# A change to a kernel

A Trainium2 kernel in raw Bass for eight cores. Each change is traced through the code before it is run; then its result is given, and at the end why.

## The inputs

From the reference program:

~~~python
D_MODEL = 1024
BATCH = 8
SEQ = 2048
DEPTH = 4
DEC_BATCH = 128
DEC_SEQ = 1
PAST_LEN = 16384
W_A = D_MODEL
W_B = D_MODEL
W_C = 2 * D_MODEL
POOL_WINDOWS = (2, 4, 8, 16)
POOL_GROUPS = 4
POOL_GW = W_A // POOL_GROUPS
POOL_CTX = 15
SGU_GROUPS = 4
SGU_GW = W_B // SGU_GROUPS
CHUNK = 128
CONV_WIDTH = 3
CONV_CTX = CONV_WIDTH - 1
N_MEM = 256
XA_HEADS = 4
XA_HD = D_MODEL // XA_HEADS
EPS = 1e-6
def setup_inputs(seed: int = 0) -> dict:
    key = jax.random.key(seed)
    ks = jax.random.split(key, 26)
    n_even = (DEPTH + 1) // 2
    n_odd = DEPTH // 2
    def nrm(k, shape, scale=1.0):
        return jax.random.normal(k, shape, jnp.float32) * scale
    return {
        "x_prompt": nrm(ks[0], (BATCH, SEQ, D_MODEL)),
        "x_sample": nrm(ks[1], (DEC_BATCH, DEC_SEQ, D_MODEL)),
        "mem_prompt": nrm(ks[2], (BATCH, N_MEM, D_MODEL)),
        "state_pool": nrm(ks[3], (n_even, DEC_BATCH, POOL_CTX, W_A)),
        "state_conv": nrm(ks[4], (n_odd, DEC_BATCH, CONV_CTX, W_C)),
        "cache_mem_k": nrm(ks[5], (DEPTH, DEC_BATCH, N_MEM, XA_HEADS, XA_HD)),
        "cache_mem_v": nrm(ks[6], (DEPTH, DEC_BATCH, N_MEM, XA_HEADS, XA_HD)),
        "norm_mix_g": 1.0 + nrm(ks[7], (DEPTH, D_MODEL), 0.05),
        "norm_xattn_g": 1.0 + nrm(ks[8], (DEPTH, D_MODEL), 0.05),
        "norm_mem_g": 1.0 + nrm(ks[9], (DEPTH, D_MODEL), 0.05),
        "w_in_ab": nrm(ks[10], (n_even, D_MODEL, 2 * W_A + 3 * W_B), D_MODEL ** -0.5),
        "pool_maps": nrm(ks[11], (n_even, POOL_GROUPS, POOL_GW, POOL_GW), POOL_GW ** -0.5),
        "pool_scale": 0.5 + nrm(ks[12], (n_even, W_A), 0.05),
        "sgu_w": nrm(ks[13], (n_even, SGU_GROUPS, CHUNK, CHUNK), CHUNK ** -0.5),
        "sgu_b": 1.0 + nrm(ks[14], (n_even, SGU_GROUPS, CHUNK), 0.1),
        "sgu_g": 1.0 + nrm(ks[15], (n_even, W_B), 0.05),
        "w_out_ab": nrm(ks[16], (n_even, W_A + W_B, D_MODEL), (W_A + W_B) ** -0.5),
        "w_in_c": nrm(ks[17], (n_odd, D_MODEL, 4 * W_C), D_MODEL ** -0.5),
        "conv_w": nrm(ks[18], (n_odd, CONV_WIDTH, W_C), CONV_WIDTH ** -0.5),
        "w_out_c": nrm(ks[19], (n_odd, W_C, D_MODEL), W_C ** -0.5),
        "w_q": nrm(ks[20], (DEPTH, D_MODEL, D_MODEL), D_MODEL ** -0.5),
        "w_k": nrm(ks[21], (DEPTH, D_MODEL, D_MODEL), D_MODEL ** -0.5),
        "w_v": nrm(ks[22], (DEPTH, D_MODEL, D_MODEL), D_MODEL ** -0.5),
        "w_o": nrm(ks[23], (DEPTH, D_MODEL, D_MODEL), D_MODEL ** -0.5),
        "norm_final_g": 1.0 + nrm(ks[24], (D_MODEL,), 0.05),
    }
~~~

## The kernel

This version passes the check below. Parts that the changes do not touch are left out, as marked.

~~~python
from contextlib import ExitStack
import numpy as np
import concourse.bass as bass
import concourse.mybir as mybir
from concourse.bass_utils import run_bass_kernel_spmd
F32 = mybir.dt.float32
BF16 = mybir.dt.bfloat16
I32 = mybir.dt.int32
AF = mybir.ActivationFunctionType
ALU = mybir.AluOpType
AX = mybir.AxisListType
NCORES = 8
D = 1024
SEQ = 2048
NS = 16
NT = SEQ + NS
DEPTH = 4
EPS = 1e-6
BLK = [(0, 512), (512, 512), (1024, 512), (1536, 512), (2048, NS)]
MBLK = [(0, 416), (416, 416), (832, 416), (1248, 416), (1664, 400)]
POOL_W = (2, 4, 8, 16)
NW = 6
NKV = 6
class Tally:
    def __init__(self, sem, step=1):
        self.sem, self.step = sem, step
        self.count, self.now, self.known = 0, {}, None
    def inc(self, *key):
        self.count += self.step
        self.now[key] = self.count
        return self.sem, self.step
    def at(self, *key):
        return self.sem, (1 if self.known is None else self.known[key])
    def settle(self):
        self.known, self.now, self.count = self.now, {}, 0
class Dry:
    def __getattr__(self, name):
        return self.call
    def call(self, *args, **kw):
        return self
def weight_order():
    cols = lambda name, i, r0, c0: (name, i, r0, 8, c0, 256)
    for i in range(DEPTH):
        j = i // 2
        if i % 2 == 0:
            kv = lambda q: (cols("w_k", i, 0, q * 256), cols("w_v", i, 0, q * 256))
            for g in (3, 2, 1, 0):
# ... lines 48 to 50 left out
                yield cols("w_in_ab", j, 0, D + g * 256)
            yield from kv(0)
            yield "pool_maps", 4 * j, 0, 2, 0, 256
            yield from kv(1)
            for q in range(4):
                yield cols("w_out_ab", j, 0, q * 256)
            for q in range(4):
                yield cols("w_in_ab", j, 0, 3 * D + q * 256)
            yield from kv(2)
            yield from kv(3)
            for q in range(4):
                yield cols("w_in_ab", j, 0, 4 * D + q * 256)
                yield cols("w_in_ab", j, 0, 2 * D + q * 256)
            for q in range(4):
# ... lines 65 to 78 left out
W_ORDER = list(weight_order())
def build_program():
    nc = bass.Bass("TRN2", target_bir_lowering=False)
    def din(name, shape):
        return nc.dram_tensor(name, list(shape), F32, kind="ExternalInput").ap()
    def dout(name, shape):
        return nc.dram_tensor(name, list(shape), F32, kind="ExternalOutput").ap()
# ... lines 86 to 98 left out
    with ExitStack() as st:
        def sb(name, shape, dt):
            return st.enter_context(nc.sbuf_tensor(name, list(shape), dt))
        def tally(name, step=1):
            t = Tally(st.enter_context(nc.semaphore(name)), step)
            tallies.append(t)
            return t
        tallies = []
        MM = tally("mm_done")
        AC = tally("act_done")
        DV = tally("dve_done")
        PO = tally("pool_done")
        WL = [tally("w_slot%d" % s, 16) for s in range(NW)]
        KL = [tally("kv_slot%d" % s, 16) for s in range(NKV)]
        XL = [tally("x_load%d" % s, 16) for s in range(5)]
        GL = tally("gains_load", 16)
        ML = tally("mem_load", 16)
        MC = [tally("mem_chunk%d" % s, 16) for s in range(4)]
        TL = tally("sgu_w_load", 16)
        CL = tally("sgu_w00_load", 16)
        SL = tally("sgu_g_load", 16)
        BL = tally("sgu_b_load", 16)
        PL = tally("state_load", 16)
        CP = tally("state_copied", 16)
        STO = tally("store_small", 16)
        STK = [tally("store_kv%d" % s, 16) for s in range(4)]
        STY = [tally("store_y%d" % s, 16) for s in range(2)]
        XP = sb("XP", [128, 8, NT], F32)
        H = sb("H", [128, 8, NT], BF16)
        YA = sb("YA", [128, 8, NT], BF16)
        WB = sb("WB", [128, NW, 2048], BF16)
        TT = sb("TT", [128, 3, 2080], F32)
        TB = sb("TB", [128, 2, NT], BF16)
        KT = sb("KT", [128, 8, 256], BF16)
        VM = sb("VM", [128, 2, 1024], BF16)
        GV = sb("GV", [128, 216], F32)
        RS = sb("RS", [128, 512], F32)
        RSS = sb("RSS", [128, NS], F32)
        RSM = sb("RSM", [128, 256], F32)
# ... lines 138 to 140 left out
        INVT = sb("INVT", [128, 4, 16], F32)
        IOT = sb("IOT", [128, 16], I32)
        WT = sb("WT", [128, 2, 4, 128], BF16)
        WSC = sb("WSC", [16, 8], F32)
        DG = sb("DG", [16, 8, 16], BF16)
        XAS = sb("XAS", [128, 8, NS], F32)
        XAL = sb("XAL", [128, 8, 15], F32)
        CSUM = sb("CSUM", [128, 8, NS], F32)
        SM1 = sb("SM1", [128, 16], F32)
        SM2 = sb("SM2", [128, 16], F32)
        SCX = sb("SCX", [128, 16, 2, NS], F32)
        CXL = sb("CXL", [128, 2, 16], F32)
        CXS = sb("CXS", [128, 16, NS], F32)
        ES = sb("ES", [128, 2, 64], BF16)
        MX = sb("MX", [128, 2, 4], F32)
        DEN = sb("DEN", [128, 2, 4], F32)
        MX64 = sb("MX64", [64, 1], F32)
        DEN64 = sb("DEN64", [64, 1], F32)
        VST = sb("VST", [128, 2], F32)
        EPSC = sb("EPSC", [128, 1], F32)
        PSA = st.enter_context(nc.psum_tensor("PSA", [128, 8, 512], F32))
        T0, T1, T2 = TT[:, 0, :], TT[:, 1, :], TT[:, 2, :]
        BUF = [T0, T1, T2]
        GVT = TT[:, 1, 0:1024]
        BS8 = TT[:, 1, 1024:2048].rearrange("p (c t) -> p c t", c=8)
        YAf = YA[:].rearrange("p a b -> p (a b)").bitcast(F32)
        MEMT = YAf[:, 0:2048].rearrange("p (k m) -> p k m", k=8)
        MSQ = YA[:].rearrange("p a b -> p (a b)")[:, 4096:6144].rearrange("p (k m) -> p k m", k=8)
        WST = YAf[:, 3072:4096].rearrange("p (j g t) -> p j g t", j=2, g=4)
        SPT = T2[:, 0:1920].rearrange("p (c s r) -> p c s r", c=8, s=NS)
        NSV = T0[0:16, 1040:2064]
        SCXf = SCX[:].rearrange("p f r s -> p (f r s)")
        SS, E64, P64 = SCXf[:, 0:128], SCXf[0:64, 128:384], SCXf[0:64, 384:512].bitcast(BF16)
        JK = TT[:, 0, :].bitcast(BF16)[:, 2080:3104].rearrange("p (a b) -> p a b", a=2)
        EE = TB[:, 0, 0:2048].rearrange("p (u k m) -> p u k m", u=2, k=4)
        PT = TB[:, 1, 0:2048].rearrange("p (u a t) -> p u a t", u=2, a=2)
        KV = [TT[:, k // 2, :].bitcast(BF16)[:, (k % 2) * 2048:(k % 2) * 2048 + 2048] for k in range(NKV)]
        def pool_order():
            return [6, 7, 4, 5, 2, 3, 0, 1]
        def keys(n):
            return KV[n % NKV].rearrange("p (c m) -> p c m", c=8)
        def values(n):
            return KV[n % NKV].rearrange("p (a c) -> p a c", a=2)
        def mnt(i):
            flat = TB[:, 0, 0:2048] if i % 2 else TT[:, 2, :].bitcast(BF16)[:, 0:2048]
            return flat.rearrange("p (k m) -> p k m", k=8)
        def mslot(i, n):
            row = TB[:, 1, :].bitcast(F32) if i % 2 else T2[:, 1024:2048]
            return row[:, (n % 4) * 256:(n % 4) * 256 + 256]
        def gcol(c):
            return GV[:, c:c + 1]
        def two(x):
            return x.rearrange("p (a b) -> p a b", a=2)
        def e1_cfg(ti):
            t0, m = (ti * 128, 128) if ti < 16 else (2048, NS)
            par = ti % 2
            return t0, m, par, ((4, 5) if par == 0 else (0, 1)), ((6, 7) if par == 0 else (2, 3))
        def unit(u):
            return (u // 4, u % 4) if u < 8 else (2 + u % 2, (u - 8) // 2)
        def beside(u):
            h, b = unit(u + 4)
            return [(2 * h + dcc, b) for dcc in range(2)]
        def values_of(u):
            return {12: range(0, 4), 13: range(4, 6), 14: range(6, 9), 15: range(9, 11), 17: (11,), 18: (12,),
                    20: (13,), 21: (14,), 23: (15,)}.get(u, ())
        GRP = {}
        WUSE = {}
        def tensor_engine(pe):
# ... lines 209 to 211 left out
            def own(b, t, *key):
                if b in held:
                    pe.wait_ge(*held[b][0].at(*held[b][1]))
                held[b] = (t, key)
            def acc(t, *key):
                b = ring["b"] % ring["n"]
                if b == ring["kept"]:
                    b = (b + 1) % ring["n"]
                ring["b"] = (b + 1) % ring["n"]
                own(b, t, *key)
                return b
            def weights(*src):
                n = wn["n"]
                wn["n"] += 1
                assert W_ORDER[n] == src
                a, c = src[3], src[5]
                pe.wait_ge(*WL[n % NW].at(n))
                return n, WB[:, n % NW, 0:a * c].rearrange("p (a b) -> p a b", a=a)
            def wcols(wd, r0, nk, c0, ncol):
                return weights(*wd, r0, nk, c0, ncol)
            def proj(w, col0, nk, src, t, name, blks=range(5), fresh=None, table=BLK, order=None,
                     gate=None):
                n, wv = w
# ... lines 235 to 249 left out
            def sums(nn, bi, b=None):
                t0, m = BLK[bi]
                if b is None:
                    b = acc(AC, "ln", nn, bi)
                else:
                    own(b, AC, "ln", nn, bi)
                GRP["ss", nn, bi] = b
                pe.wait_ge(*AC.at("sq", nn, bi))
                for kc in range(8):
                    ins = pe.matmul(PSA[:, b, 0:m], lhsT=onesb[:], rhs=H[:, kc, t0:t0 + m],
                                    start=(kc == 0), stop=(kc == 7))
                ins.then_inc(*MM.inc("ss", nn, bi))
            def out_proj(wd, r0, name, order, early):
                for pr in range(4):
                    w = wcols(wd, r0, 8, pr * 256, 256)
                    for jj in range(2):
                        first = pr == 0 and jj == 0
                        if first:
                            pe.wait_ge(*DV.at(*early))
                        proj(w, jj * 128, 8, YA, DV, ("x", *name, pr * 2 + jj), table=MBLK,
                             order=order if first else None, gate=DV.at("y", *name) if first else None)
            def out_group(name, nn, bi, fc, w, bs, early=None):
                wn, wv = w
                if early:
# ... lines 274 to 291 left out
            def out_blocks(wd, r0, name, nn, early):
                w = []
                bs = None
                for bi in range(4):
                    if bi == 3:
                        bs = acc(DV, "xs", *name)
                        GRP["xs", *name] = bs
                        ring["kept"] = bs
                    for fc in range(8):
                        if bi == 0 and fc % 2 == 0:
                            w.append(wcols(wd, r0, 8, fc * 128, 256))
                        out_group(name, nn, bi, fc, w[fc // 2], bs, early if bi == 0 and fc == 0 else None)
            def memory_sums():
                b = acc(AC, "mln")
                GRP["mss"] = b
                pe.wait_ge(*AC.at("msq"))
                for kc in range(8):
                    ins = pe.matmul(PSA[:, b, 0:256], lhsT=onesb[:], rhs=MSQ[:, kc, :], start=(kc == 0), stop=(kc == 7))
                ins.then_inc(*MM.inc("mss"))
            def memory_kv(i, q):
                MN = mnt(i)
                if i % 2 == 0 and q >= 2:
                    ring["b"] = 0 if q == 2 else 6
                n, wv = wcols(("w_k", i), 0, 8, q * 256, 256)
                if q == 0:
                    pe.wait_ge(*DV.at("mnt", i, 7))
                for jj in range(2):
                    b = acc(AC, "kv", i, q * 4 + jj)
                    GRP["kv", i, q * 4 + jj] = b
                    for kc in range(8):
                        ins = pe.matmul(PSA[:, b, 0:256], lhsT=wv[:, kc, jj * 128:(jj + 1) * 128], rhs=MN[:, kc, :],
                                        start=(kc == 0), stop=(kc == 7))
                    ins.then_inc(*MM.inc("kv", i, q * 4 + jj))
                WUSE[n] = ("kv", i, q * 4 + 1)
                n, wv = wcols(("w_v", i), 0, 8, q * 256, 256)
                for a in range(2):
                    b = acc(AC, "kv", i, q * 4 + 2 + a)
                    GRP["kv", i, q * 4 + 2 + a] = b
                    for kc in range(8):
                        ins = pe.matmul(PSA[:, b, 0:256], lhsT=MN[:, kc, a * 128:(a + 1) * 128], rhs=wv[:, kc, :],
                                        start=(kc == 0), stop=(kc == 7))
                    ins.then_inc(*MM.inc("kv", i, q * 4 + 2 + a))
                WUSE[n] = ("kv", i, q * 4 + 3)
            def even_layer(i):
                j = i // 2
                wab = ("w_in_ab", j)
                def grouped(g):
                    pm = weights("pool_maps", 4 * j + g, 0, 2, 0, 256)
                    pe.wait_ge(*DV.at("pooled", j, g * 2 + 1))
                    for jj in range(2):
                        proj(pm, jj * 128, 2, TB, DV, ("ya", j, g * 2 + jj), table=MBLK)
# ... lines 343 to 366 left out
                        memory_sums()
                memory_kv(i, 0)
                grouped(0)
                memory_kv(i, 1)
                out_proj(("w_out_ab", j), 0, (i, 0), [2, 3, 4, 5, 6, 7, 0, 1], ("ya", j, 3, 4))
                wvs = [wcols(wab, 0, 8, 3 * D + q * 256, 256) for q in range(4)]
                def v_tile(ti):
                    t0, m, par, vb, mb = e1_cfg(ti)
                    for b in vb:
                        own(b, DV, *(("nsv", j) if ti == 16 else ("vn", j, ti)))
                    for q in range(4):
                        for kc in range(8):
                            ins = pe.matmul(PSA[0:m, vb[q // 2], (q % 2) * 256:(q % 2) * 256 + 256],
                                            lhsT=H[:, kc, t0:t0 + m], rhs=wvs[q][1][:, kc, :],
                                            start=(kc == 0), stop=(kc == 7))
                    ins.then_inc(*MM.inc("v", j, ti))
                    for q in range(4):
                        WUSE[wvs[q][0]] = ("v", j, ti)
                def mix_tile(ti):
                    t0, m, par, vb, mb = e1_cfg(ti)
                    vn = TB[0:m, par, 0:1024]
                    if ti == 0:
                        pe.wait_ge(*PO.at("wt"))
                    if ti == 16:
                        own(mb[0], DV, "mixs", j, 7)
                        pe.wait_ge(*DV.at("dg"))
                        pe.wait_ge(*DV.at("vn", j, ti))
                        for cc in range(8):
                            ins = pe.matmul(PSA[:, mb[0], cc * 16:(cc + 1) * 16], lhsT=vn[:, cc * 128:(cc + 1) * 128],
                                            rhs=DG[:, j * 4 + cc // 2, :], start=True, stop=True)
                    else:
                        for b in mb:
                            own(b, DV, "mix", j, ti)
                        pe.wait_ge(*DV.at("vn", j, ti))
                        for cc in range(8):
                            ins = pe.matmul(PSA[:, mb[cc // 4], (cc % 4) * 128:(cc % 4) * 128 + 128],
                                            lhsT=vn[:, cc * 128:(cc + 1) * 128], rhs=WT[:, j, cc // 2, :],
                                            start=True, stop=True)
                    ins.then_inc(*MM.inc("mix", j, ti))
                v_tile(0)
                memory_kv(i, 2)
                for ti in range(1, 17):
                    v_tile(ti)
                    mix_tile(ti - 1)
                memory_kv(i, 3)
                mix_tile(16)
                for pr in range(4):
                    wg = wcols(wab, 0, 8, 4 * D + pr * 256, 256)
# ... lines 415 to 458 left out
                def queries(dc, bi):
                    proj(wq[dc // 2], (dc % 2) * 128, 8, H, AC, ("q", i, dc), [bi], nn if dc == 0 else None)
# ... lines 461 to 473 left out
                def turn(u):
                    b = acc(AC, "pt", i, u)
                    GRP["t", i, u] = b
                    pe.wait_ge(*DV.at("en", i, u))
                    for k in range(4):
                        for mt in range(2):
                            ins = pe.transpose(out=PSA[:, b, :].bitcast(BF16)[:, mt * 512 + k * 128:mt * 512 + k * 128 + 128],
                                               in_=EE[:, u % 2, k, mt * 128:(mt + 1) * 128], identity=identb[:])
                    ins.then_inc(*MM.inc("t", i, u))
                def mixed(u):
                    h = unit(u)[0]
                    pe.wait_ge(*AC.at("pt", i, u))
                    for dcc in range(2):
                        b = acc(DV, "o", i, u, dcc)
                        GRP["pv", i, u, dcc] = b
                        for mt in range(2):
                            ins = pe.matmul(PSA[:, b, :], lhsT=VM[:, mt, (2 * h + dcc) * 128:(2 * h + dcc + 1) * 128],
                                            rhs=PT[:, u % 2, mt, :], start=(mt == 0), stop=(mt == 1))
                        ins.then_inc(*MM.inc("pv", i, u, dcc))
                def sample_scores(s):
                    n = i * 32 + s
                    pe.wait_ge(*KL[n % NKV].at(n))
                    kt = keys(n)
                    for mt in range(2):
                        for h in range(4):
                            c = mt * 64 + s * 4 + h
                            for dcc in range(2):
                                ins = pe.matmul(PSA[:, 7, c:c + 1], lhsT=kt[:, 2 * h + dcc, mt * 128:(mt + 1) * 128],
                                                rhs=YA[:, 2 * h + dcc, 2048 + s:2049 + s],
                                                start=(dcc == 0), stop=(dcc == 1))
                    ins.then_inc(*MM.inc("kv_use", n))
# ... lines 505 to 591 left out
            def final():
                sums(8, 3)
                sums(8, 4)
            pe.wait_ge(*PO.at("identb"))
            for i in range(DEPTH):
                if i % 2 == 0:
# ... lines 598 to 602 left out
        def scalar_engine(act):
            def rstd(nn, bi):
                rs, n = (RSS[:], NS) if bi == 4 else (RS[:], 512)
                act.wait_ge(*MM.at("ss", nn, bi))
                if 0 < bi < 4:
                    act.wait_ge(*DV.at("h", nn, bi - 1, 7))
                act.activation(out=rs, in_=PSA[:, GRP["ss", nn, bi], 0:n], func=AF.Ln, bias=EPSC[:, 0:1],
                               scale=1.0 / D).then_inc(*AC.inc("ln", nn, bi))
                act.wait_ge(*AC.at("ln", nn, bi))
                act.activation(out=rs, in_=rs, func=AF.Exp, scale=-0.5).then_inc(*AC.inc("rs", nn, bi))
            def square(nn, bi, fc):
                t0, n = BLK[bi]
                act.activation(out=H[:, fc, t0:t0 + n], in_=XP[:, fc, t0:t0 + n],
                               func=AF.Square).then_inc(*AC.inc("sq", nn, bi, fc))
                if fc == 7:
                    AC.now["sq", nn, bi] = AC.count
            def out_group(name, nn, bi, fc):
                act.wait_ge(*DV.at("x", *name, fc, bi))
                square(nn, bi, fc)
                if fc == 1 and bi:
                    rstd(nn, bi - 1)
            def out_last(name, nn):
                act.wait_ge(*DV.at("xs", *name))
                act.activation(out=H[:, :, 2048:2064], in_=XP[:, :, 2048:2064],
                               func=AF.Square).then_inc(*AC.inc("sq", nn, 4))
                rstd(nn, 3)
                rstd(nn, 4)
            def out_blocks(name, nn):
                for bi in range(4):
                    for fc in range(8):
                        out_group(name, nn, bi, fc)
                out_last(name, nn)
            def memory_sums():
                act.wait_ge(*ML.at(0))
                act.activation(out=MSQ, in_=MEMT, func=AF.Square).then_inc(*AC.inc("msq"))
                act.wait_ge(*MM.at("mss"))
                act.activation(out=RSM[:], in_=PSA[:, GRP["mss"], 0:256], func=AF.Ln, bias=EPSC[:, 0:1],
                               scale=1.0 / D).then_inc(*AC.inc("mln"))
                act.wait_ge(*AC.at("mln"))
                act.activation(out=RSM[:], in_=RSM[:], func=AF.Exp, scale=-0.5).then_inc(*AC.inc("mrs"))
            def memory_kv(i, q):
                for k in range(4):
                    n = q * 4 + k
                    b = GRP["kv", i, n]
                    act.wait_ge(*MM.at("kv", i, n))
                    if q:
                        act.wait_ge(*STK[n % 4].at(i, n - 4))
                        act.wait_ge(*DV.at("kvc", i, n - 4))
                    act.activation(out=mslot(i, n), in_=PSA[:, b, 0:256], func=AF.Copy).then_inc(*AC.inc("kv", i, n))
            def even_layer(i):
                j = i // 2
# ... lines 654 to 667 left out
                def gates(cc, bi):
                    t0, n = MBLK[bi]
                    b = GRP[("ga", j, cc), bi]
                    act.wait_ge(*MM.at("ga", j, cc, bi))
                    act.activation(out=YA[:, cc, t0:t0 + n], in_=PSA[:, b, 0:n],
                                   func=AF.Silu).then_inc(*AC.inc("ga", j, cc, bi))
                def first_norm(bi):
                    act.wait_ge(*XL[bi].at(0))
                    for fc in range(8):
                        square(0, bi, fc)
                    rstd(0, bi)
# ... lines 679 to 681 left out
                for k, cc in enumerate(pool_order()):
                    if k:
# ... lines 684 to 686 left out
                        if i == 0 and k == 2:
                            act.wait_ge(*PO.at("wt"))
                        for bi in range(5):
                            gates(cc, bi)
                        if i == 0 and k == 1:
                            memory_sums()
                        if k == 7:
                            memory_kv(i, 0)
                            memory_kv(i, 1)
                        continue
                    for bi in range(5):
                        if i == 0 and bi < 4:
# ... lines 699 to 701 left out
                for ti in range(17):
# ... lines 703 to 710 left out
                                   scale=1.0 / D).then_inc(*AC.inc("vln", j, ti))
                    act.wait_ge(*AC.at("vln", j, ti))
                    act.activation(out=vst, in_=vst, func=AF.Exp, scale=-0.5).then_inc(*AC.inc("vrs", j, ti))
                    if ti in (0, 16):
                        memory_kv(i, 2 if ti == 0 else 3)
                for pr in range(4):
                    for jj in range(2):
                        cc = pr * 2 + jj
# ... lines 719 to 759 left out
            def attention(i):
                nxt = 2 * i + 2
                def queries(dc, bi):
                    t0, n = BLK[bi]
                    b = GRP[("q", i, dc), bi]
                    act.wait_ge(*MM.at("q", i, dc, bi))
                    act.activation(out=YA[:, dc, t0:t0 + n], in_=PSA[:, b, 0:n], func=AF.Copy,
                                   scale=-0.0625).then_inc(*AC.inc("q", i, dc, bi))
                def exps(u):
                    if u >= 2:
                        act.wait_ge(*MM.at("t", i, u - 2))
                    for k in range(4):
                        b = GRP["s", i, u, k // 2]
                        act.wait_ge(*DV.at("mx", i, u, k // 2))
                        act.activation(out=EE[:, u % 2, k, :], in_=PSA[:, b, (k % 2) * 256:(k % 2) * 256 + 256],
                                       func=AF.Exp, scale=-1.0, bias=MX[:, u % 2, k:k + 1],
                                       accum_out=DEN[:, u % 2, k:k + 1]).then_inc(*AC.inc("ex", i, u, k))
                def turned(u):
                    b = GRP["t", i, u]
                    act.wait_ge(*MM.at("t", i, u))
                    if u >= 2:
                        act.wait_ge(*MM.at("pv", i, u - 2, 1))
                    act.activation(out=PT[:, u % 2], in_=two(PSA[:, b, :].bitcast(BF16)),
                                   func=AF.Copy).then_inc(*AC.inc("pt", i, u))
# ... lines 784 to 816 left out
                out_last((i, 2), nxt)
            act.wait_ge(*PO.at("epsc"))
            for i in range(DEPTH):
                if i % 2 == 0:
# ... lines 821 to 824 left out
        def vector_engine(dve):
            def gain_base(nn):
                return 112 if nn == 8 else (nn // 2) * 8 + (nn % 2) * 32
            def normed(nn, bi, kc0, kc1):
                t0, n = BLK[bi]
                rs = RSS[:] if bi == 4 else RS[:]
                if kc0 == 0:
                    dve.wait_ge(*AC.at("rs", nn, bi))
                for kc in range(kc0, kc1):
                    out = XP[:, kc, t0:t0 + n] if nn == 8 else H[:, kc, t0:t0 + n]
                    dve.scalar_tensor_tensor(out=out, in0=XP[:, kc, t0:t0 + n], scalar=gcol(gain_base(nn) + kc),
                                             in1=rs, op0=ALU.mult, op1=ALU.mult).then_inc(*DV.inc("h", nn, bi, kc))
            def out_group(name, nn, bi, fc):
                t0, n = BLK[bi]
                b = GRP[("x", *name, fc), bi]
                dve.wait_ge(*MM.at("x", *name, fc, bi))
                dve.tensor_tensor(out=XP[:, fc, t0:t0 + n], in0=PSA[:, b, 0:n], in1=XP[:, fc, t0:t0 + n],
                                  op=ALU.add).then_inc(*DV.inc("x", *name, fc, bi))
                if 2 <= fc <= 5 and bi:
                    normed(nn, bi - 1, 2 * fc - 4, 2 * fc - 2)
            def out_last(name, nn):
                dve.wait_ge(*MM.at("xs", *name))
                dve.tensor_tensor(out=XP[:, :, 2048:2064],
                                  in0=PSA[:, GRP["xs", *name], 0:128].rearrange("p (c s) -> p c s", c=8),
                                  in1=XP[:, :, 2048:2064], op=ALU.add).then_inc(*DV.inc("xs", *name))
                normed(nn, 3, 0, 8)
                normed(nn, 4, 0, 8)
            def out_blocks(name, nn):
                for bi in range(4):
                    for fc in range(8):
                        out_group(name, nn, bi, fc)
                out_last(name, nn)
            def residual(name):
                for fc in range(8):
                    for bi, (t0, n) in enumerate(MBLK):
                        b = GRP[("x", *name, fc), bi]
                        dve.wait_ge(*MM.at("x", *name, fc, bi))
                        dve.tensor_tensor(out=XP[:, fc, t0:t0 + n], in0=PSA[:, b, 0:n], in1=XP[:, fc, t0:t0 + n],
                                          op=ALU.add).then_inc(*DV.inc("x", *name, fc, bi))
            def setup():
                dve.wait_ge(*PO.at("iota"))
                dve.tensor_copy(out=SM1[:], in_=IOT[:]).then_inc(*DV.inc("iot"))
                dve.wait_ge(*DV.at("iot"))
# ... lines 868 to 878 left out
                dve.wait_ge(*CL.at(0))
                dve.wait_ge(*PO.at("ident"))
                for g in range(8):
                    ins = dve.tensor_scalar(out=DG[:, g, :], in0=ident[0:16, 0:16], scalar1=WSC[:, g:g + 1],
                                            scalar2=None, op0=ALU.mult)
                ins.then_inc(*DV.inc("dg"))
            def memory_norm(i, k0=0, k1=8):
                MN = mnt(i)
                if i == 0:
                    dve.wait_ge(*AC.at("mrs"))
                for kc in range(k0, k1):
                    dve.wait_ge(*MC[kc % 4].at(i, kc))
                    dve.scalar_tensor_tensor(out=MN[:, kc, :], in0=mslot(i, kc), scalar=gcol(64 + i * 8 + kc),
                                             in1=RSM[:], op0=ALU.mult, op1=ALU.mult).then_inc(*DV.inc("mnt", i, kc))
            def memory_kv(i, q):
                for k in range(4):
                    n = q * 4 + k
                    out = KT[:, q * 2 + k, :] if k < 2 else VM[:, k - 2, q * 256:(q + 1) * 256]
                    dve.wait_ge(*AC.at("kv", i, n))
                    dve.tensor_copy(out=out, in_=mslot(i, n)).then_inc(*DV.inc("kvc", i, n))
            def even_layer(i):
                j = i // 2
                def pooled(cc):
# ... lines 902 to 905 left out
                    while sh < w:
                        dve.tensor_tensor(out=BUF[nxt][:, 16:2064], in0=BUF[cur][:, 16:2064],
                                          in1=BUF[cur][:, 16 - sh:2064 - sh],
                                          op=ALU.add).then_inc(*DV.inc("psum", j, cc, sh))
                        dve.wait_ge(*DV.at("psum", j, cc, sh))
                        cur = nxt
                        nxt = 2 if cur == 1 else 1
                        sh *= 2
                    S = BUF[cur]
# ... lines 915 to 923 left out
                    dve.tensor_tensor(out=SM2[:], in0=CSUM[:, cc, :], in1=XAS[:, cc, :],
                                      op=ALU.add).then_inc(*DV.inc("sm", j, cc))
                    dve.wait_ge(*DV.at("sm", j, cc))
                    dve.tensor_tensor(out=TB[:, jj, 0:16], in0=SM1[:], in1=T0[:, 16:32], op=ALU.subtract)
                    dve.scalar_tensor_tensor(out=TB[:, jj, 2048:2064], in0=SM2[:], scalar=1.0 / w,
                                             in1=XAS[:, cc, :], op0=ALU.mult,
                                             op1=ALU.subtract).then_inc(*DV.inc("pooled", j, cc))
                def grouped(g):
                    for jj in range(2):
                        cc = g * 2 + jj
                        for bi, (t0, n) in enumerate(MBLK):
                            b = GRP[("ya", j, cc), bi]
                            dve.wait_ge(*MM.at("ya", j, cc, bi))
                            dve.wait_ge(*AC.at("ga", j, cc, bi))
                            dve.scalar_tensor_tensor(out=YA[:, cc, t0:t0 + n], in0=PSA[:, b, 0:n],
                                                     scalar=gcol(96 + j * 8 + cc), in1=YA[:, cc, t0:t0 + n],
                                                     op0=ALU.mult, op1=ALU.mult).then_inc(*DV.inc("ya", j, cc, bi))
# ... lines 941 to 946 left out
                for cc in range(8):
                    w = POOL_W[cc // 2]
                    dve.tensor_reduce(out=CSUM[:, cc, :], in_=SPT[:, cc, :, 16 - w:15], axis=AX.X,
                                      op=ALU.add).then_inc(*DV.inc("csum", j, cc))
                dve.wait_ge(*DV.at("csum", j, 7))
                dve.memset(T2[:, 0:16], 0.0).then_inc(*DV.inc("t2zero", j))
# ... lines 953 to 961 left out
                    if g == 1:
                        memory_norm(i, 0, 4)
                DV.now["y", i, 0] = DV.count
                memory_kv(i, 1)
                residual((i, 0))
                def v_norm(ti):
                    t0, m, par, vb, mb = e1_cfg(ti)
                    vps, vst = PSA[0:m, vb[0]:vb[0] + 2, :], VST[0:m, par:par + 1]
                    dve.wait_ge(*AC.at("vrs", j, ti))
                    if ti >= 2:
                        dve.wait_ge(*MM.at("mix", j, ti - 2))
                    if ti == 0:
                        dve.wait_ge(*SL.at(j))
                    dve.scalar_tensor_tensor(out=two(TB[0:m, par, 0:1024]), in0=vps, scalar=vst, in1=two(GVT[0:m, :]),
                                             op0=ALU.mult, op1=ALU.mult).then_inc(*DV.inc("vn", j, ti))
                    if ti == 16:
                        dve.scalar_tensor_tensor(out=two(NSV), in0=vps, scalar=vst, in1=two(GVT[0:16, :]),
                                                 op0=ALU.mult, op1=ALU.mult).then_inc(*DV.inc("nsv", j))
                def v_mix(ti):
                    t0, m, par, vb, mb = e1_cfg(ti)
                    dve.wait_ge(*MM.at("mix", j, ti))
                    if ti == 0:
                        dve.wait_ge(*BL.at(j))
                    if ti < 16:
                        dve.tensor_tensor(out=YA[:, :, t0:t0 + 128],
                                          in0=PSA[:, mb[0]:mb[0] + 2, :].rearrange("p a (c t) -> p (a c) t", c=4),
                                          in1=BS8, op=ALU.add).then_inc(*DV.inc("mix", j, ti))
                        return
                    for cc in range(8):
                        ins = dve.tensor_scalar(out=YA[:, cc, 2048:2064], in0=PSA[:, mb[0], cc * 16:(cc + 1) * 16],
                                                scalar1=BS8[:, cc, 0:1], scalar2=None, op0=ALU.add)
                    ins.then_inc(*DV.inc("mixs", j, 7))
                v_norm(0)
                memory_kv(i, 2)
                for ti in range(1, 17):
                    v_norm(ti)
                    v_mix(ti - 1)
                memory_kv(i, 3)
                v_mix(16)
                for pr in range(4):
                    for jj in range(2):
# ... lines 1003 to 1016 left out
            def odd_layer(i):
# ... lines 1018 to 1023 left out
                for fc in range(16):
# ... lines 1025 to 1035 left out
                    dve.scalar_tensor_tensor(out=T2[:, 16:2064], in0=T1[:, 15:2063], scalar=gcol(cw + 16),
                                             in1=T2[:, 16:2064], op0=ALU.mult,
                                             op1=ALU.add).then_inc(*DV.inc("conv1", j, fc))
                    dve.wait_ge(*DV.at("cs0", j, fc))
                    dve.scalar_tensor_tensor(out=T2[:, 2064:2080], in0=SCX[:, fc, 1, :], scalar=gcol(cw + 16),
                                             in1=T2[:, 2064:2080], op0=ALU.mult,
                                             op1=ALU.add).then_inc(*DV.inc("cs1", j, fc))
                    dve.wait_ge(*DV.at("cs1", j, fc))
                    dve.scalar_tensor_tensor(out=T2[:, 16:2080], in0=T1[:, 16:2080], scalar=gcol(cw + 32),
                                             in1=T2[:, 16:2080], op0=ALU.mult,
                                             op1=ALU.add).then_inc(*DV.inc("conv2", j, fc))
                    dve.wait_ge(*DV.at("conv2", j, fc))
                    for bi, (t0, n) in enumerate(MBLK):
# ... lines 1049 to 1070 left out
                def lowest(u):
                    for tp in range(2):
                        b = GRP["s", i, u, tp]
                        dve.wait_ge(*MM.at("s", i, u, tp))
                        dve.tensor_reduce(out=MX[:, u % 2, 2 * tp:2 * tp + 2], in_=two(PSA[:, b, :]), axis=AX.X,
                                          op=ALU.min).then_inc(*DV.inc("mx", i, u, tp))
                def weigh(u):
                    dve.wait_ge(*AC.at("ex", i, u, 3))
                    dve.reciprocal(out=DEN[:, u % 2, :], in_=DEN[:, u % 2, :]).then_inc(*DV.inc("rd", i, u))
                    dve.wait_ge(*DV.at("rd", i, u))
                    for k in range(4):
                        ins = dve.tensor_scalar(out=EE[:, u % 2, k, :], in0=EE[:, u % 2, k, :],
                                                scalar1=DEN[:, u % 2, k:k + 1], scalar2=None, op0=ALU.mult)
                    ins.then_inc(*DV.inc("en", i, u))
                def mixed(u):
                    h, bi = unit(u)
                    t0 = BLK[bi][0]
                    for dcc in range(2):
                        b = GRP["pv", i, u, dcc]
                        dve.wait_ge(*MM.at("pv", i, u, dcc))
                        dve.tensor_copy(out=YA[:, 2 * h + dcc, t0:t0 + 512],
                                        in_=PSA[:, b, :]).then_inc(*DV.inc("o", i, u, dcc))
# ... lines 1093 to 1134 left out
        def gpsimd_engine(pool):
            wn = {"n": 0}
            def weights(count):
                for _ in range(count):
                    n = wn["n"]
                    wn["n"] += 1
                    a, c = W_ORDER[n][3], W_ORDER[n][5]
                    if n >= NW:
                        pool.wait_ge(*MM.at(*WUSE[n - NW]))
                    pool.dma_start(out=WB[:, n % NW, 0:a * c], in_=wst_d[n][:, 0:a * c]).then_inc(*WL[n % NW].inc(n))
            def cache(i, first, last):
                for k in range(first, last):
                    n = i * 32 + k
                    if k < NKV:
                        if k == 0 and i % 2:
                            pool.wait_ge(*DV.at("odd", i // 2, 15))
                        elif k == 0:
                            pool.wait_ge(*DV.at("mixs", i // 2, 7))
                            pool.wait_ge(*STO.at("nsv", i // 2))
                            for m in range(4):
                                pool.wait_ge(*STK[m].at(i, 12 + m))
                    else:
                        pool.wait_ge(*MM.at("kv_use", n - NKV))
                    if k < 16:
                        pool.dma_start(out=keys(n), in_=ckt_d[i, k]).then_inc(*KL[n % NKV].inc(n))
                    else:
                        pool.dma_start(out=values(n), in_=cv_d[i, k - 16]).then_inc(*KL[n % NKV].inc(n))
            pool.memset(onesb[:], 1.0).then_inc(*PO.inc("onesb"))
            pool.memset(EPSC[:], EPS).then_inc(*PO.inc("epsc"))
            weights(4)
            pool.memset(ident[:], 1.0).then_inc(*PO.inc("onesf"))
            pool.wait_ge(*PO.at("onesf"))
            pool.affine_select(out=ident[:], in_=ident[:], pattern=[[-1, 128]], compare_op=ALU.is_equal, fill=0.0,
                               base=0, channel_multiplier=1).then_inc(*PO.inc("ident"))
            pool.iota(IOT[:], pattern=[[1, 16]], base=1, channel_multiplier=0).then_inc(*PO.inc("iota"))
            pool.affine_select(out=identb[:], in_=onesb[:], pattern=[[-1, 128]], compare_op=ALU.is_equal, fill=0.0,
                               base=0, channel_multiplier=1).then_inc(*PO.inc("identb"))
            weights(2)
            pool.wait_ge(*TL.at(0))
            for j in range(2):
                ins = pool.affine_select(out=WT[:, j], in_=WST[:, j], pattern=[[0, 4], [1, 128]], compare_op=ALU.is_ge,
                                         fill=0.0, base=0, channel_multiplier=-1)
            ins.then_inc(*PO.inc("wt"))
            for i in range(DEPTH):
                if i % 2 == 0:
                    weights(32 - 6)
                    cache(i, 0, 6)
                    weights(8 + 4)
                else:
                    weights(48 - 6)
                    weights(2)
                    cache(i, 0, 6)
                    weights(2)
                cache(i, 6, 16)
                weights(2)
                cache(i, 16, 22)
                weights(2)
                cache(i, 22, 32)
                if i + 1 < DEPTH:
                    weights(6)
        def sync_engine(sp):
            def memory_load(i):
                for kc in range(8):
                    if kc >= 4:
                        sp.wait_ge(*DV.at("mnt", i, kc - 4))
                    sp.dma_start(out=mslot(i, kc), in_=memt_d[:, kc, :]).then_inc(*MC[kc % 4].inc(i, kc))
            def memory_store(i, n0=0, n1=16):
                for n in range(n0, n1):
                    q, k = n // 4, n % 4
                    sp.wait_ge(*AC.at("kv", i, n))
                    if k < 2:
                        sp.dma_start(out=nmk_d[i][:, q * 2 + k, :], in_=mslot(i, n)).then_inc(*STK[k].inc(i, n))
                    else:
                        sp.dma_start(out=nmv_d[i, k - 2][:, q * 256:(q + 1) * 256],
                                     in_=mslot(i, n)).then_inc(*STK[k].inc(i, n))
            sp.dma_start(out=GV[:], in_=gains_d).then_inc(*GL.inc(0))
            sp.dma_start(out=WSC[:], in_=sgu00_d.partition_broadcast(16)).then_inc(*CL.inc(0))
            for bi in range(5):
                t0, n = BLK[bi]
                sp.dma_start(out=XP[:, :, t0:t0 + n], in_=xt_d[:, :, t0:t0 + n]).then_inc(*XL[bi].inc(0))
            for i in range(DEPTH):
                j = i // 2
# ... lines 1217 to 1238 left out
                    sp.dma_start(out=nsv_d[j], in_=NSV).then_inc(*STO.inc("nsv", j))
                    memory_store(i, 12, 16)
                else:
                    sp.dma_start(out=SCX[:], in_=sconvt_d[j]).then_inc(*PL.inc(i))
                    sp.wait_ge(*MM.at("pv", i - 1, 15, 1))
                    memory_load(i)
                    sp.dma_start(out=nch_d[j], in_=sconv_d[j][:, 1, :]).then_inc(*CP.inc(i))
# ... lines 1246 to 1273 left out
_CACHE = {}
def kernel(**inputs):
# ... lines 1276 to 1279 left out
    I = {k: np.asarray(v) for k, v in inputs.items()}
# ... lines 1281 to 1310 left out
    R = res.results
# ... lines 1312 to 1325 left out
~~~

## The check

Each version is built for the chip and then run in the instruction-level simulator with its race detector on. The run must end, and the outputs must be finite and agree with the reference within bounds. A version can fail by a data race, a semaphore race, a deadlock, NaN or inf, wrong values, a read of memory that it has not written, or a refusal by the build. The simulator fills memory that was never written with NaN and refuses most reads of bytes that still belong to an earlier tile.

## Change 1, to the kernel above

~~~diff
--- before.py
+++ after.py
@@ -51,13 +51,12 @@
                 yield cols("w_in_ab", j, 0, D + g * 256)
             yield from kv(0)
             yield "pool_maps", 4 * j, 0, 2, 0, 256
-            yield from kv(1)
             for q in range(4):
                 yield cols("w_out_ab", j, 0, q * 256)
             for q in range(4):
                 yield cols("w_in_ab", j, 0, 3 * D + q * 256)
-            yield from kv(2)
-            yield from kv(3)
+            for q in range(1, 4):
+                yield from kv(q)
             for q in range(4):
                 yield cols("w_in_ab", j, 0, 4 * D + q * 256)
                 yield cols("w_in_ab", j, 0, 2 * D + q * 256)
@@ -170,6 +169,7 @@
         SPT = T2[:, 0:1920].rearrange("p (c s r) -> p c s r", c=8, s=NS)
         NSV = T0[0:16, 1040:2064]
         SCXf = SCX[:].rearrange("p f r s -> p (f r s)")
+        SQA = SCXf[:, 0:512]
         SS, E64, P64 = SCXf[:, 0:128], SCXf[0:64, 128:384], SCXf[0:64, 384:512].bitcast(BF16)
         JK = TT[:, 0, :].bitcast(BF16)[:, 2080:3104].rearrange("p (a b) -> p a b", a=2)
         EE = TB[:, 0, 0:2048].rearrange("p (u k m) -> p u k m", u=2, k=4)
@@ -254,8 +254,14 @@
                 else:
                     own(b, AC, "ln", nn, bi)
                 GRP["ss", nn, bi] = b
-                pe.wait_ge(*AC.at("sq", nn, bi))
-                for kc in range(8):
+                if nn:
+                    pe.wait_ge(*AC.at("sq", nn, bi))
+                added = nn and bi < 4
+                if added:
+                    pe.wait_ge(*PO.at("added", nn, bi))
+                for kc in (0, 1, 6, 7) if added else range(8):
+                    if nn == 0:
+                        pe.wait_ge(*AC.at("sq", nn, bi, kc))
                     ins = pe.matmul(PSA[:, b, 0:m], lhsT=onesb[:], rhs=H[:, kc, t0:t0 + m],
                                     start=(kc == 0), stop=(kc == 7))
                 ins.then_inc(*MM.inc("ss", nn, bi))
@@ -310,8 +316,8 @@
                 ins.then_inc(*MM.inc("mss"))
             def memory_kv(i, q):
                 MN = mnt(i)
-                if i % 2 == 0 and q >= 2:
-                    ring["b"] = 0 if q == 2 else 6
+                if i % 2 == 0 and q:
+                    ring["b"] = 0 if q == 1 else 6
                 n, wv = wcols(("w_k", i), 0, 8, q * 256, 256)
                 if q == 0:
                     pe.wait_ge(*DV.at("mnt", i, 7))
@@ -367,7 +373,6 @@
                         memory_sums()
                 memory_kv(i, 0)
                 grouped(0)
-                memory_kv(i, 1)
                 out_proj(("w_out_ab", j), 0, (i, 0), [2, 3, 4, 5, 6, 7, 0, 1], ("ya", j, 3, 4))
                 wvs = [wcols(wab, 0, 8, 3 * D + q * 256, 256) for q in range(4)]
                 def v_tile(ti):
@@ -404,10 +409,12 @@
                                             start=True, stop=True)
                     ins.then_inc(*MM.inc("mix", j, ti))
                 v_tile(0)
-                memory_kv(i, 2)
+                memory_kv(i, 1)
                 for ti in range(1, 17):
                     v_tile(ti)
                     mix_tile(ti - 1)
+                    if ti == 8:
+                        memory_kv(i, 2)
                 memory_kv(i, 3)
                 mix_tile(16)
                 for pr in range(4):
@@ -692,7 +699,6 @@
                             memory_sums()
                         if k == 7:
                             memory_kv(i, 0)
-                            memory_kv(i, 1)
                         continue
                     for bi in range(5):
                         if i == 0 and bi < 4:
@@ -711,8 +717,8 @@
                                    scale=1.0 / D).then_inc(*AC.inc("vln", j, ti))
                     act.wait_ge(*AC.at("vln", j, ti))
                     act.activation(out=vst, in_=vst, func=AF.Exp, scale=-0.5).then_inc(*AC.inc("vrs", j, ti))
-                    if ti in (0, 16):
-                        memory_kv(i, 2 if ti == 0 else 3)
+                    if ti in (0, 8, 16):
+                        memory_kv(i, 1 + ti // 8)
                 for pr in range(4):
                     for jj in range(2):
                         cc = pr * 2 + jj
@@ -962,7 +968,6 @@
                     if g == 1:
                         memory_norm(i, 0, 4)
                 DV.now["y", i, 0] = DV.count
-                memory_kv(i, 1)
                 residual((i, 0))
                 def v_norm(ti):
                     t0, m, par, vb, mb = e1_cfg(ti)
@@ -992,10 +997,12 @@
                                                 scalar1=BS8[:, cc, 0:1], scalar2=None, op0=ALU.add)
                     ins.then_inc(*DV.inc("mixs", j, 7))
                 v_norm(0)
-                memory_kv(i, 2)
+                memory_kv(i, 1)
                 for ti in range(1, 17):
                     v_norm(ti)
                     v_mix(ti - 1)
+                    if ti == 8:
+                        memory_kv(i, 2)
                 memory_kv(i, 3)
                 v_mix(16)
                 for pr in range(4):
@@ -1159,9 +1166,25 @@
                         pool.dma_start(out=keys(n), in_=ckt_d[i, k]).then_inc(*KL[n % NKV].inc(n))
                     else:
                         pool.dma_start(out=values(n), in_=cv_d[i, k - 16]).then_inc(*KL[n % NKV].inc(n))
+            def add(nn, bi, part=(0, 1)):
+                t0, n = BLK[bi]
+                hi, lo = H[:, 0, t0:t0 + n], H[:, 1, t0:t0 + n]
+                for fc in ((1, 2, 3), (4, 5))[part[0]] if len(part) == 1 else (1, 2, 3, 4, 5):
+                    pool.wait_ge(*AC.at("sq", nn, bi, fc))
+                    if fc > 1:
+                        pool.wait_ge(*PO.at("add", nn, bi, fc - 1))
+                    elif bi:
+                        pool.wait_ge(*PO.at("added", nn, bi - 1))
+                    pool.tensor_tensor(out=SQA, in0=hi if fc == 1 else SQA, in1=H[:, fc, t0:t0 + n],
+                                       op=ALU.add).then_inc(*PO.inc("add", nn, bi, fc))
+                if 1 in part:
+                    pool.wait_ge(*PO.at("add", nn, bi, 5))
+                    pool.tensor_copy(out=hi, in_=SQA).then_inc(*PO.inc("high", nn, bi))
+                    pool.wait_ge(*PO.at("high", nn, bi))
+                    pool.tensor_tensor(out=lo, in0=SQA, in1=hi, op=ALU.subtract).then_inc(*PO.inc("added", nn, bi))
             pool.memset(onesb[:], 1.0).then_inc(*PO.inc("onesb"))
             pool.memset(EPSC[:], EPS).then_inc(*PO.inc("epsc"))
-            weights(4)
+            weights(1)
             pool.memset(ident[:], 1.0).then_inc(*PO.inc("onesf"))
             pool.wait_ge(*PO.at("onesf"))
             pool.affine_select(out=ident[:], in_=ident[:], pattern=[[-1, 128]], compare_op=ALU.is_equal, fill=0.0,
@@ -1169,29 +1192,51 @@
             pool.iota(IOT[:], pattern=[[1, 16]], base=1, channel_multiplier=0).then_inc(*PO.inc("iota"))
             pool.affine_select(out=identb[:], in_=onesb[:], pattern=[[-1, 128]], compare_op=ALU.is_equal, fill=0.0,
                                base=0, channel_multiplier=1).then_inc(*PO.inc("identb"))
-            weights(2)
+            pool.wait_ge(*XL[0].at(0))
+            weights(1)
+            pool.wait_ge(*XL[2].at(0))
+            weights(1)
+            pool.wait_ge(*XL[4].at(0))
+            weights(3)
             pool.wait_ge(*TL.at(0))
             for j in range(2):
                 ins = pool.affine_select(out=WT[:, j], in_=WST[:, j], pattern=[[0, 4], [1, 128]], compare_op=ALU.is_ge,
                                          fill=0.0, base=0, channel_multiplier=-1)
             ins.then_inc(*PO.inc("wt"))
             for i in range(DEPTH):
+                nn, nxt = 2 * i + 1, 2 * i + 2
                 if i % 2 == 0:
                     weights(32 - 6)
                     cache(i, 0, 6)
-                    weights(8 + 4)
+                    weights(10)
                 else:
-                    weights(48 - 6)
-                    weights(2)
+                    weights(48 - 4)
                     cache(i, 0, 6)
-                    weights(2)
+                for bi in range(3):
+                    add(nn, bi)
+                weights(1)
+                add(nn, 3)
+                weights(1)
                 cache(i, 6, 16)
                 weights(2)
                 cache(i, 16, 22)
                 weights(2)
-                cache(i, 22, 32)
                 if i + 1 < DEPTH:
-                    weights(6)
+                    weights(2)
+                add(nxt, 0, (0,))
+                cache(i, 22, 26)
+                add(nxt, 0, (1,))
+                cache(i, 26, 28)
+                add(nxt, 1, (0,))
+                cache(i, 28, 31)
+                add(nxt, 1, (1,))
+                cache(i, 31, 32)
+                add(nxt, 2)
+                if i + 1 < DEPTH:
+                    weights(1)
+                add(nxt, 3)
+                if i + 1 < DEPTH:
+                    weights(3)
         def sync_engine(sp):
             def memory_load(i):
                 for kc in range(8):
@@ -1239,6 +1284,7 @@
                     sp.dma_start(out=nsv_d[j], in_=NSV).then_inc(*STO.inc("nsv", j))
                     memory_store(i, 12, 16)
                 else:
+                    sp.wait_ge(*PO.at("added", 2 * i, 3))
                     sp.dma_start(out=SCX[:], in_=sconvt_d[j]).then_inc(*PL.inc(i))
                     sp.wait_ge(*MM.at("pv", i - 1, 15, 1))
                     memory_load(i)
~~~

### Trace

1. Hunks in the diff's order.
 - `weight_order`: `kv(1)` leaves its place before the first `w_out_ab`; `kv(1)`, `kv(2)`, `kv(3)` now follow the four `w_in_ab` columns at `3 * D`. This touches W_ORDER indices and the slots of WB.
 - `SQA = SCXf[:, 0:512]`: a new F32 alias over all of SCX, hence over SS, E64 and P64.
 - PE `sums`: for nn 0 it waits per kc; for other nn with bi < 4 it waits on PO "added" and reads kc 0, 1, 6, 7.
 - PE `memory_kv`: ring start 0 for q 1, and 6 for q 2 and 3.
 - PE `even_layer`: `memory_kv(i, 1)` moves after `v_tile(0)`, `memory_kv(i, 2)` into the loop at ti 8.
 - ACT and DVE: the same moves.
 - Pool: new `add` (SQA, H columns 0 and 1), weight batches regrouped, waits on XL at the start.
 - SP: the SCX load of an odd layer waits on PO "added", 2*i, 3.

2. Weight totals. An even layer holds 20 w_in_ab, 4 pool_maps, 8 w_out_ab, 8 w_k/w_v, 4 w_q and 4 w_o blocks, 48 in all. The pool's new even batches are 26 + 10 + 1 + 1 + 2 + 2 + 2 + 1 + 3 = 48. The odd ones are 44 + 1 + 1 + 2 + 2 + 2 + 1 + 3 = 56, against 32 + 8 + 8 + 4 + 4 = 56. The start issues 1 + 1 + 1 + 3 = 6, as `32 - 6` needs. The counts agree.

3. Does the PE ask for the weights in the new order? In `even_layer` it runs `memory_kv(i, 0)`, `grouped(0)`, `out_proj`, then `wvs = [wcols(wab, 0, 8, 3 * D + q * 256, 256) for q in range(4)]`, then kv 1, 2, 3. That matches the new order, so `assert W_ORDER[n] == src` holds here.

4. Indices for layer 0, counted back from 48. w_o is 44 to 47, w_q 40 to 43, the second half of w_out_ab 36 to 39, and the `4 * D`/`2 * D` pairs 28 to 35. Before these stand kv(1) at 22, 23, kv(2) at 24, 25 and kv(3) at 26, 27. The four wvs are 18 to 21. Lines 65 to 78 are partly hidden, but the relative distance needs only printed lines: wvs start at n, kv(1) is n+4 and n+5, kv(2) is n+6 and n+7.

5. Slots. `WB[:, n % NW, ...]` with NW = 6 puts 18 to 21 in slots 0 to 3, kv(1) in 4 and 5, kv(2) in 0 and 1. Question: can 24 be loaded into slot 0 while weight 18 is still needed?
 The pool runs `if n >= NW: pool.wait_ge(*MM.at(*WUSE[n - NW]))`, so for n = 24 it waits on the use of 18.
 `v_tile` sets, on every call, `WUSE[wvs[q][0]] = ("v", j, ti)`. After the trace through ti = 16 the entry for 18 is ("v", 0, 16). The pool therefore waits for the MM increment of `v_tile(16)`.

6. The PE side at the same time. First trips: `v_tile(0)`; `memory_kv(0, 1)` on weights 22, 23. Those need the uses of 16 and 17 (the first `out_proj`), so they arrive. ti 1 to 7: `v_tile(ti)`, `mix_tile(ti - 1)`. Trip ti = 8: `v_tile(8)`, `mix_tile(7)`, then `if ti == 8: memory_kv(i, 2)`.
 Its first act is `wcols(("w_k", i), 0, 8, q * 256, 256)`, which executes `pe.wait_ge(*WL[n % NW].at(n))` with n = 24. WL[0] gets its increment for 24 only from the pool's DMA, which stands behind the wait on ("v", 0, 16).
 `v_tile(16)` is issued on the PE after this wait. The PE waits for the pool, the pool for the PE.

7. Can another instruction meet either wait? WL[0] is incremented only by `weights` on the pool, and MM only by PE matmuls in program order; MM's count at ("v", 0, 16) exceeds everything issued up to ti = 8. The pool's index 24 lies inside its first `weights(32 - 6)` batch (6 to 31), and the pool queue has no path past the wait. The old order placed kv(2) at n+4, n+5 and needed kv(3), at n+6, only after `v_tile(16)`, so the same slot rule was satisfied there. The cycle is closed in the new code.

8. Banks of the moved blocks. q 1 starts at bank 0 after `v_tile(0)` on 4, 5 and takes 0 to 3, if `kept` does not shift it. q 2 starts at 6 and takes 6, 7, 0, 1, whose holders are mix 6 and vn 7. `own` waits on both, and DVE reaches both before ti 8 ends. These close by `own`.

9. mslot reuse: ACT for q > 0 waits `STK[n % 4].at(i, n - 4)` and `DV.at("kvc", i, n - 4)`. Both name the earlier occupant, so the overwrite is guarded. The SP store order in lines 1217 to 1238 is hidden and stays undecided.

10. `add`. SQA holds 512 F32 per partition, equal to 16·2·16 of SCX, so it is in bounds. All operands are in SBUF; the Trainium skill's GPSIMD page bars that engine only from PSUM. It also warns that consecutive Pool instructions are no barrier between cores; here each core reads its own partitions, and "add", "high" and "added" are waited on anyway. hi plus lo carries columns 0 to 5 and the PE adds 6 and 7, so the sum is complete. start at kc 0 and stop at kc 7 remain.

11. SQA over P64: `add(nxt, 0)` waits on squares that follow out-projection matmuls. Whether those follow the P64 reads on the PE lies in omitted attention lines. The first `add` of a layer has no direct wait on the previous one, but its square depends on PE sums that waited for "added". The SCX reload waits on "added", 2*i, 3, the norm made by layer i-1.

12. Pool waits around `add`: in layer 0 index 42 needs the use of 36, at block 3 of `out_blocks`, before `sums(1, 3)`; no cycle shows there. Whether the values loaded after `add(nxt, 0, (0,))` come in time rests on hidden attention lines.

13. Weighing. The cycle of steps 5 to 7 is met in layer 0, on every schedule, before any `add` runs, and depends only on printed lines. The hidden places in steps 9, 11 and 12 are only possible faults and come no earlier with certainty. The forecast is a hang: PE at WL[0] for weight 24, pool at MM ("v", 0, 16).

Verdict before the run: it deadlocks (chance of passing: 3 in 100).

### Result

The version deadlocked.

~~~text
DeadlockException: Deadlock detected!
simulate(): machine quiescent with 5 timeline(s) still parked — deadlock:
  Core 0: PE waits for PL, PL waits for PE.
  Core 0: PE is stuck at I-1904 (EventSemaphore, just before kernel.py:328): w_slot0 (Sem104) is 64 and must be >= 80. PL I-30610 (DMACopy, kernel.py:1151) would add 16, but comes 1 instruction after I-30609, where PL is stuck; 30 more instructions would add to it.
  Core 0: PL is stuck at I-30609 (EventSemaphore, just before kernel.py:1151): mm_done (Sem100) is 191 and must be >= 210. PE I-1913 (Matmult, kernel.py:328) would add 1, but comes 9 instructions after I-1904, where PE is stuck; 2038 more instructions would add to it.
  Core 0: DVE is stuck at I-25934 (EventSemaphore, just before kernel.py:904): act_done (Sem101) is 184 and must be >= 185. ACT I-22140 (Activation, kernel.py:658) would add 1, but comes 3 instructions after I-22137, where ACT is stuck; 1494 more instructions would add to it.
  Core 0: SP is stuck at I-31872 (EventSemaphore, just before kernel.py:1251): act_done (Sem101) is 184 and must be >= 185. ACT I-22140 (Activation, kernel.py:658) would add 1, but comes 3 instructions after I-22137, where ACT is stuck; 1494 more instructions would add to it.
  Core 0: ACT is stuck at I-22137 (EventSemaphore, just before kernel.py:658): mm_done (Sem100) is 191 and must be >= 192. PE I-1913 (Matmult, kernel.py:328) would add 1, but comes 9 instructions after I-1904, where PE is stuck; 2038 more instructions would add to it.
~~~

## Trying a fix

Steps 5 to 7 found this fault. The message's w_slot0 at 64 of 80 is `WL[0]` for weight 24; the pool's mm_done at 191 of 210 is ("v", 0, 16). With `NW` 6, kv 2 fits only after `v_tile(16)`, so its three call sites move there together.

~~~diff
--- before.py
+++ after.py
@@ -414,6 +414,5 @@
                     v_tile(ti)
                     mix_tile(ti - 1)
-                    if ti == 8:
-                        memory_kv(i, 2)
+                memory_kv(i, 2)
                 memory_kv(i, 3)
                 mix_tile(16)
@@ -718,6 +717,8 @@
                     act.wait_ge(*AC.at("vln", j, ti))
                     act.activation(out=vst, in_=vst, func=AF.Exp, scale=-0.5).then_inc(*AC.inc("vrs", j, ti))
-                    if ti in (0, 8, 16):
-                        memory_kv(i, 1 + ti // 8)
+                    if ti == 0:
+                        memory_kv(i, 1)
+                memory_kv(i, 2)
+                memory_kv(i, 3)
                 for pr in range(4):
                     for jj in range(2):
@@ -1002,6 +1003,5 @@
                     v_norm(ti)
                     v_mix(ti - 1)
-                    if ti == 8:
-                        memory_kv(i, 2)
+                memory_kv(i, 2)
                 memory_kv(i, 3)
                 v_mix(16)
~~~

The PE now issues `v_tile(16)` before it waits for weight 24, so the pool can fill slots 0 and 1. Kv 2 and kv 3 both take banks 6, 7, 0, 1, guarded by `own`; the `mslot` columns keep their waits. The order of the matrix weights is unchanged. The main risk is a second fault in `add`, over `SQA` and left-out attention lines, which the hang in layer 0 could have hidden. Chance of passing: 74 in 100.

The patched version passed the check.

The pass confirms that all five engines get past the cycle. It settles the aliases and left-out lines only in the simulator; the patched version was not run on a chip. The patch cures the fault and gives up kv 2's place inside the loop at ti = 8. The try's "kv 2 fits only after `v_tile(16)`" holds for this weight order; kv 2's blocks ordered before `wvs` could be used earlier.

## Why change 1 failed

The rule comes from the code: a slot of `WB` is refilled only after the last use recorded in `WUSE`, and each `wvs` block keeps its slot until `v_tile(16)`. Before the change `wvs` were 20 to 23, so kv(2)'s 24 reused the slot of 18, a `w_out_ab` block. A chip would hang too: the Trainium skill's hang page names unsatisfiable semaphore waits as a cause.

The trace in hindsight. The trace's forecast was right. Steps 5 and 6 decided it, and they hold. The message confirms the slot, the two waits and the place in `memory_kv`.

Step 4 placed its indices by counting back through partly hidden order; `w_slot0` at 64 and 80 confirms 24. Steps 9, 11 and 12 rested on left-out lines, and the failing run settles none of them: it stopped in layer 0 at the load for kv(2), before the remaining kv stores and before any `add`. The pass of the patched version covers those stores, `add` and its SCX alias, which it keeps, in the simulator only.

To carry over. When a weight's use, or its place in the load order, moves on a ring of slots, compute the index NW earlier and its last recorded use, then check that the consumer issues that use before it waits for the new load.
